# A change to a kernel

A Trainium2 kernel in raw Bass. Each change is traced through the code before it is run; then its result is given, and at the end why.

## The inputs

From the reference program:

~~~python
D_MODEL = 1024
BATCH = 1
SEQ = 256
DEPTH = 1
GLA_HEADS = 4
GLA_DK = 128
GLA_DV = 128
GLA_RANK = 16
GLA_TAU = 16.0
GLA_CHUNK = 16
DIL_PATTERNS = ((128, 1), (512, 4), (2048, 16))
DIL_GROUPS = 3
DIL_HEADS = 4
DIL_DH = 128
DIL_BLOCK = 128
N_GROUPS = 4
EXPERTS_PER_GROUP = 8
N_EXPERTS = N_GROUPS * EXPERTS_PER_GROUP
TOP_K = 2
D_EXPERT = 512
MOE_BLOCK = 128
EPS = 1e-6
GLA_QK_W = GLA_HEADS * GLA_DK
GLA_V_W = GLA_HEADS * GLA_DV
DIL_W = DIL_HEADS * DIL_DH
SPLIT_SIZES = (GLA_QK_W, GLA_QK_W, GLA_V_W, GLA_V_W, GLA_RANK) + (DIL_W,) * (3 * DIL_GROUPS)
IN_COLS = sum(SPLIT_SIZES)
SPLIT_POINTS = tuple(int(v) for v in np.cumsum(SPLIT_SIZES)[:-1])
ALIBI_SLOPES = tuple(2.0 ** (-8.0 * (i + 1) / (DIL_GROUPS * DIL_HEADS)) for i in range(DIL_GROUPS * DIL_HEADS))
DEPTH_2 = 2
HEAD_DIM = 64
A_HEADS = D_MODEL // 256
B_HEADS = D_MODEL // 256
C_HEADS = D_MODEL // 128
A_WIDTH = A_HEADS * HEAD_DIM
B_WIDTH = B_HEADS * HEAD_DIM
C_WIDTH = C_HEADS * HEAD_DIM
def setup_inputs(seed=0):
    out = dict(first_inputs(seed))
    for name, value in second_inputs(seed + 1).items():
        if name != "x":
            out[name + "_2"] = value
    return out
def setup_inputs(seed=0):
    import zlib
    import numpy as np
    out = dict(_drawn_inputs(seed))
    spreads = {}
    factors = {'dil_k_norm_g': 4.219,
     'b_branch_gate': 4.479,
     'b_router_group': 8.0,
     'rw_k_k_2': 4.023,
     'router_b_2': 2.765}
    for name, (base, spread) in spreads.items():
        noise = np.random.default_rng([zlib.crc32(name.encode()), seed]).standard_normal(out[name].shape)
        drawn = base * np.exp(spread * noise) if base else spread * noise
        out[name] = jnp.asarray(drawn.astype(out[name].dtype))
    for name, factor in factors.items():
        out[name] = (out[name] * factor).astype(out[name].dtype)
    return out
~~~

## The kernel

This version passes the check below. Parts that the changes do not touch are left out, as marked.

~~~python
import itertools
from contextlib import ExitStack
import numpy as np
import concourse.bass as bass
from concourse import mybir
F32 = mybir.dt.float32
I32 = mybir.dt.int32
F32R = mybir.dt.float32r
ALU = mybir.AluOpType
ACT = mybir.ActivationFunctionType
AX = mybir.AxisListType.X
P = 128
S = 256
NT = S // P
D = 1024
KC = D // P
EPS = 1e-6
BIG = 1e30
# ... lines 19 to 23 left out
N_GROUPS, PER_GROUP = 4, 8
NE1, DE1 = 32, 512
ZA = 4 * GW + RANK
ZB = 9 * GW
LAYERS = 2
# ... lines 29 to 31 left out
RC = 64
# ... lines 33 to 36 left out
DFF, NE2 = 2816, 8
# ... lines 38 to 42 left out
FB = 256
# ... lines 44 to 47 left out
RAW, HIGH = 9, 5
PIECE = 2048
TOGETHER = 4
# ... lines 51 to 53 left out
        self.flat, self.at = flat, 0
    def take(self, *shape):
        n = int(np.prod(shape))
        view = self.flat[:, self.at:self.at + n]
        self.at += n
        assert self.at <= self.flat.shape[1], (self.at, self.flat.shape)
        if len(shape) == 2:
            return view.rearrange("p (a b) -> p a b", a=shape[0])
        if len(shape) == 3:
            return view.rearrange("p (a b c) -> p a b c", a=shape[0], b=shape[1])
        if len(shape) == 4:
            return view.rearrange("p (a b c d) -> p a b c d", a=shape[0], b=shape[1], c=shape[2])
        return view
class Group:
    def __init__(self, size):
        self.size, self.pieces, self.done, self.high = size, [], {"act": 0, "dve": 0}, None
# ... lines 70 to 73 left out
        self.tile, self.col, self.n, self.off, self.engine, self.evac, self.q = tile, col, n, off, engine, evac, q
def emit(nc, d, out):
    ctx = ExitStack()
    with ctx:
        ctx.enter_context(nc.allow_non_contiguous_dma(reason="small per-feature parameters"))
        def sb(name, shape, dt=F32):
            return ctx.enter_context(nc.sbuf_tensor(name, shape, dt))
        def sem(name):
            return ctx.enter_context(nc.semaphore(name))
        ps = ctx.enter_context(nc.psum_tensor("ps", [P, 8, 512], F32))
# ... lines 84 to 90 left out
        hT, hT_parts = sb_split("hT", [P, KC, S])
        ident = sb("ident", [P, P])
# ... lines 93 to 105 left out
        cmp_neg = sb("cmp_neg", [P, NT, 16])
        desc = sb("desc", [P, 32])
# ... lines 108 to 113 stand in the diff
        dil_gT = sb("dil_gT", [P, 2, DG])
        r1_w = sb("r1_w", [P, KC, 36])
        r1_b = sb("r1_b", [P, 36])
        l_gT = sb("l_gT", [P, 3 * LAYERS, KC])
# ... lines 118 to 120 left out
        r2_b = sb("r2_b", [P, NE2])
# ... lines 122 to 124 left out
        freq = sb("freq", [P, ROPE_HALF])
        cos_t = sb("cos_t", [P, NT, ROPE_HALF])
# ... lines 127 to 133 stand in the diff
        gla_mask = MT.take(P)
# ... lines 135 to 139 left out
        MT.at = TOP = n_arena - 4544
# ... lines 141 to 147 left out
        upper, split, used = sem("upper"), sem("split"), sem("used")
# ... lines 149 to 183 left out
        count_steps("nsa_tensor", {"nsa_q": 1, "nsa_blkT": 1, "nsa_k": 1, "nsa_hidT": 1, "nsa_qr": 1, "nsa_cmp": 1,
                                   "nsa_sc": 1, "nsa_pcturned": 1, "nsa_abT": 1})
# ... lines 186 to 189 left out
        def sig(name):
            name = step_place[name][0] if name in step_place else name
            if name not in sems:
                sems[name] = sem(name)
            return sems[name]
# ... lines 195 to 201 left out
        jobs_of, pieces_of = {}, {}
        def new_piece(copies, group=None):
# ... lines 204 to 215 left out
        def project(name, weight, kc, width, engines, group, first=0, chunked=False):
# ... lines 217 to 279 left out
        moe_before = {"step": 0, "bucket": 0, "group": 0}
        def plan_moe(name, w1, w3, w2, buckets, per_bucket, width, gain_row):
# ... lines 282 to 307 left out
            moe_before["step"] += len(f.plan)
# ... lines 309 to 314 stand in the diff
            f.fills = [f.slots.count(s) for s in range(SLOTS)]
# ... lines 316 to 325 left out
        moe1 = plan_moe("moe1", d["w_gate"][0], d["w_up"][0], d["w_down"][0], N_GROUPS, PER_GROUP, DE1, d["norm2_g"])
        cmp_pieces, group_in, group_out, group_ple = [], [], [], []
        for l in range(LAYERS):
# ... lines 329 to 336 left out
            else:
                moe2 = plan_moe("moe2", d["moe_w1_2"][0], d["moe_w3_2"][0], d["moe_w2_2"][0], NE2, 1, DFF, d["g_ffn_2"][l:l + 1])
# ... lines 339 to 341 left out
        def end_stage(eng, name):
            stage_no[name] += 1
            eng.drain().then_inc(stage_done, 1)
            eng.wait_ge(stage_done, 4 * stage_no[name])
        steps = {"dve": 0, "act": 0}
        def vstep(dve, ins):
            steps["dve"] += 1
            ins.then_inc(dve_step, 1)
            dve.wait_ge(dve_step, steps["dve"])
# ... lines 351 to 403 left out
            def at(self, name, value):
                return self(name), value
# ... lines 406 to 423 left out
        def split_high(act, p):
            act.wait_ge(piece_ready[p.slot], p.ready)
            if p.at >= p.group.size:
                act.wait_ge(used, p.group.pieces[p.at - p.group.size].n + 1)
            act.copy(high_flat(p), raw_flat(p)).then_inc(upper, 1)
        def split_low(dve, p):
            dve.wait_ge(upper, p.k)
            dve.tensor_tensor(raw_flat(p, ring_parts_flat), raw_flat(p), f32(high_flat(p)), ALU.subtract).then_inc(split, 1)
        def split_until(eng, engine, group, n):
            for p in group.pieces[group.done[engine]:n]:
                (split_high if engine == "act" else split_low)(eng, p)
            group.done[engine] = max(group.done[engine], min(n, len(group.pieces)))
        def pe_project(pe, name, xT):
            hi, lo = xT
            jobs = jobs_of[name]
            for p in pieces_of[name]:
                pe.wait_ge(split, p.k)
                a, b = high_of(p, p.width), low_of(p, p.width)
                for j in p.jobs:
                    if p.c0 == 0 and j.q >= 4:
                        e = jobs[j.q - 4]
                        pe.wait_ge(evac_act if e.engine == "act" else evac_dve, e.evac)
# ... lines 446 to 450 left out
                    if j is p.jobs[-1]:
# ... lines 452 to 458 stand in the diff
                    between(i)
                if not p.last:
                    continue
                for j in p.jobs:
# ... lines 463 to 481 stand in the diff
            base = XT_AT[name]
            for b in range(KC // 2):
                if low is None and (engine == "act") != (b % 2 == 0):
                    continue
                eng.wait_ge(sig("xT_psum"), base + 2 * b + 2)
                if low is not None and engine == "dve":
                    eng.wait_ge(sig("xT_upper"), XU_AT[name] + b + 1)
                for c in (2 * b, 2 * b + 1):
# ... lines 490 to 501 left out
                    else:
                        eng.scalar_tensor_tensor(out=low[:, c, :], in0=src, scalar=gain[:, c:c + 1], in1=f32(hT_parts[:, c, :]),
# ... lines 504 to 540 stand in the diff
                end_stage(pool, "gpsimd")
# ... lines 542 to 552 stand in the diff
                end_stage(act, "scalar")
# ... lines 554 to 556 left out
            def pool_(pool):
# ... lines 558 to 575 stand in the diff
            def pool_(pool):
                if pool_more:
                    pool_more(pool)
                end_stage(pool, "gpsimd")
            return pe_, act_, dve_, pool_
# ... lines 581 to 622 left out
        MI.at = NT * D + D
# ... lines 624 to 664 left out
        def masks_dve(dve):
# ... lines 666 to 729 left out
            dve.drain()
# ... lines 731 to 739 left out
        def highs(*starts):
            return [high_parts[:, a - HI_BASE:a - HI_BASE + PIECE] for a in starts]
        group_a.high = highs(spare, 7728, 9776, 11824)
        group_b.high = highs(spare, 11264, 13312, 15360)
# ... lines 744 to 751 stand in the diff
        g_lrT = MA.take(S)
        g_y, g_a, g_b, g_c = [MA.take(GH, S) for _ in range(4)]
# ... lines 754 to 758 left out
        za = MA.take(NT, ZA)
# ... lines 760 to 927 left out
        MB = Arena(arena)
        MB.at = b1_at
        zb = MB.take(NT, ZB)
# ... lines 931 to 1066 left out
        MC = Arena(arena)
        MC.at = b1_at
        c_bias = MC.take(2 * D)
        c_gate = MC.take(NT, 2 * D)
# ... lines 1071 to 1077 stand in the diff
            return dve.tensor_tensor(c_t[:, j.tile, j.col:j.col + j.n], src,
                                     c_gate[:, j.tile, D + j.col:D + j.col + j.n], ALU.mult)
        def residual_copy(dve, j, src):
# ... lines 1081 to 1091 stand in the diff
        assert MR.at <= MR_AT + MR_SIZE
        def router_pe(pe, w, n, f):
# ... lines 1094 to 1097 left out
            pe.wait_ge(sig("routed"), f.number)
# ... lines 1099 to 1103 left out
            for t in range(NT):
                mm = pe.matmul(ps[:, 6, NT * nb:(NT + 1) * nb], ones[:], r_hit[:, t, 0:nb], start=(t == 0), stop=(t == NT - 1))
            mm.then_inc(sig("placed"), 1)
# ... lines 1107 to 1113 stand in the diff
            dve.tensor_scalar(r_place[:, :, 0:nb], r_place[:, :, 0:nb], -1.0, None, ALU.add)
# ... lines 1115 to 1179 stand in the diff
        m_xl = MX.take(NT, D)
        m_xh = MX.take(NT, D)
        MX.at = MR_AT + MR_SIZE
# ... lines 1183 to 1187 left out
        m_gain = arena[:, MX.at:MX.at + D]
# ... lines 1189 to 1196 left out
        MX = Arena(high_parts)
        MX.at = HI_AT - HI_BASE
        m_rows3 = [MX.take(KC, TOGETHER - 1, P) for _ in range(2)]
        m_rows = [(e_hT, e_hT_lo)] + [tuple(a[:, :, q, :] for a in m_rows3) for q in range(TOGETHER - 1)]
        moe1.group.high = moe2.group.high = [MX.take(PIECE) for _ in range(HIGH)]
        MF = Arena(arena)
        MF.at = MR_AT + MR_SIZE
        e_y = MF.take(D)
        assert MF.at <= LOW_2
        MF.at = LOW_2 + KC * S
        f_sg, f_hid = MF.take(2, FB), MF.take(2, FB)
        e_selT = MF.take(S)
        e_gate = MF.take(PER_GROUP)
        MX = Arena(arena_parts)
        MX.at = MF.at
# ... lines 1212 to 1214 left out
        MX = Arena(high_parts)
        MX.at = HI_AT - HI_BASE
# ... lines 1217 to 1219 left out
        MX.at = HI_AT - HI_BASE
        ffn.group.high = [MX.take(PIECE) for _ in range(6)]
# ... lines 1222 to 1231 left out
        def dense_pe(pe, f):
# ... lines 1233 to 1272 left out
            pe.drain().then_inc(sig("ffn_end"), 1)
# ... lines 1274 to 1276 left out
        def dense_act(act, f):
            def hidden(k, t):
                act.wait_ge(sig("ffn_turned"), NT * k + t + 1)
# ... lines 1280 to 1285 stand in the diff
                    if t == 0:
                        split_high(act, f.down[k])
                    if held:
                        hidden(*held)
# ... lines 1290 to 1297 stand in the diff
            act.copy(x[:, 0, :], ps[:, 0:2, :].rearrange("p a b -> p (a b)"))
            end_stage(act, "scalar")
        def dense_dve(dve, f):
            def hidden(k, t):
                dve.wait_ge(sig("ffn_hidT_upper"), NT * k + t + 1)
                flat_hi, flat_lo = [a[:, t].rearrange("p c n -> p (c n)") for a in (x_hidT, x_hidT_lo)]
# ... lines 1304 to 1309 stand in the diff
                    if t == 0:
                        split_low(dve, f.down[k])
                    if held:
                        hidden(*held)
# ... lines 1314 to 1322 stand in the diff
            dve.tensor_copy(x[:, 1, :], ps[:, 2:4, :].rearrange("p a b -> p (a b)"))
# ... lines 1324 to 1334 left out
        def moe_gather(pe, f, m, g):
            pe.wait_ge(*m.at("sel", g + 1))
            for c in range(KC):
                for t in range(NT):
                    dst = ps[:, 5 + c // 4, (c % 4) * P:(c % 4 + 1) * P]
# ... lines 1340 to 1350 left out
        def moe_pe_bucket(pe, f, m, g, last):
            def turn(k):
                pe.wait_ge(*m.at("hid", g * f.steps + k + 1))
                if k == 0:
                    pe.wait_ge(*m.at("added", 4 * g + 3))
# ... lines 1356 to 1481 left out
                dve.tensor_tensor(cols, cols, ps[:, ADD_BANKS[q], :], ALU.add).then_inc(m("added"), 1)
# ... lines 1483 to 1672 left out
        def moe_main_dve(dve, f):
# ... lines 1674 to 1711 left out
                dve.tensor_tensor(cols, cols, ps[:, 5 + q % 3, :], ALU.add).then_inc(sig("moe_added"), 1)
# ... lines 1713 to 1744 left out
# ... lines 1745 to 1755 stand in the diff
            ins.then_inc(sig("moe_xl"), 1)
            end_stage(pool, "gpsimd")
        def moe_split_act(act, f):
            act.wait_ge(sig("moe_xg"), f.number)
            act.copy(m_xh.rearrange("p t n -> p (t n)"), nt_xn.rearrange("p t n -> p (t n)")).then_inc(sig("moe_xh"), 1)
        def moe_gain_act(act, f):
            act.dma_start(m_gain, f.gain_row.to_broadcast([P, D])).then_inc(sig("moe_gain"), 16)
# ... lines 1763 to 1767 left out
        def stage_moe_rest(f):
            m = Pass()
            after, ahead = (group_in[0], 2) if f is moe1 else (group_ple[1], 1)
# ... lines 1771 to 1776 stand in the diff
                    moe_act_pass(act, f, m)
# ... lines 1778 to 1784 stand in the diff
# ... lines 1785 to 1796 left out
# ... lines 1797 to 1805 stand in the diff
            vstep(dve, dve.tensor_copy(small[:, 64:66], pos_i[:]))
            vstep(dve, dve.tensor_tensor(a2, small[:, 64:66].unsqueeze(2).to_broadcast([P, NT, ROPE_HALF]),
# ... lines 1808 to 1827 left out
        def rope_act(act):
# ... lines 1829 to 1831 left out
            act.activation(cos_t[:].rearrange("p t n -> p (t n)"), a, ACT.Sin, scale=0.5).then_inc(sig("rope_sin"), 1)
        MG = Arena(arena)
        MG.at = ml_at
# ... lines 1835 to 1885 left out
        MW.at = ml_at
        HP = BH // 2
# ... lines 1888 to 1922 left out
        def shift_act(act, l):
            act.wait_ge(evac_act, max(j.evac for j in jobs_of[f"in_{l}"][0:4]))
            even = P - 16
            for t in range(NT):
                act.dma_start(w_prev[1:even + 1, t, :], z[0:even, t, ZB0:ZC0]).then_inc(sig("rw_prev"), 16)
            for t in range(NT):
                act.dma_start(w_prev[even + 1:P, t, :].rearrange("p (a n) -> p a n", a=16),
                              z[even:P - 1, t, ZB0:ZC0].rearrange("p (a n) -> p a n", a=16)).then_inc(sig("rw_prev"), 16)
            act.dma_start(w_prev[0:1, 1, :].rearrange("p (a n) -> p a n", a=16),
                          z[P - 1:P, 0, ZB0:ZC0].rearrange("p (a n) -> p a n", a=16)).then_inc(sig("rw_prev"), 16)
# ... lines 1933 to 1944 left out
        def rwkv(l):
            def at(name, k=1):
                return ended(name, k, l)
# ... lines 1948 to 2148 left out
            def dve_(dve):
# ... lines 2150 to 2252 left out
                dve.tensor_scalar(small[:, 16:24], small[:, 0:8], 1.0 / HD, GN_EPS, ALU.mult, ALU.add).then_inc(sig("rw_var"), 1)
# ... lines 2254 to 2260 left out
        MN = Arena(arena)
        MN.at = ml_at
# ... lines 2263 to 2275 left out
        n_sm = [MN.take(4, S) for _ in range(3)]
# ... lines 2277 to 2283 stand in the diff
        GROUPS = [(br, t, g) for br in range(2) for t in range(NT) for g in range(CG)]
# ... lines 2285 to 2287 left out
        def nsa(l):
            def at(name, k, per):
                return ended(name, k, l, per)
            def pe_(pe):
# ... lines 2292 to 2311 left out
                for k, p in enumerate(cmp_pieces[l]):
                    pe.wait_ge(piece_ready[p.slot], p.ready)
# ... lines 2314 to 2558 left out
        MP = Arena(arena)
        MP.at = 8192
        p_gate = MP.take(NT, D)
        p_rows = MP.take(NT, PLE)
        p_t = MP.take(NT, D)
# ... lines 2564 to 2570 stand in the diff
# ... lines 2571 to 2592 left out
        def gates_load(act):
            act.dma_start(c_bias, d["b_branch_gate"].to_broadcast([P, 2 * D])).then_inc(sig("gate_bias"), 16)
        def with_before(stage, act_first=None, dve_first=None, act_last=None):
            pe_, act_, dve_, pool_ = stage
            def act2(act):
                if act_first:
                    act_first(act)
                act_(act)
            def dve2(dve):
                if dve_first:
                    dve_first(dve)
                dve_(dve)
            return pe_, act2, dve2, pool_
        def sum_dve(dve):
            dve.wait_ge(evac_dve, jobs_of["y_att"][-1].evac)
# ... lines 2608 to 2618 stand in the diff
        MO = Arena(arena)
        o_gain = MO.take(D)
        o_y = MO.take(NT, D)
        def final_stage():
# ... lines 2623 to 2645 stand in the diff
            with_before(stage_project("gates", (hT_parts, low_1), dve_copy=gates_copy, act_more=gates_act), act_first=gates_load,
# ... lines 2647 to 2655 left out
            stage_moe_rest(moe1),
# ... lines 2657 to 2664 stand in the diff
# ... lines 2665 to 2676 left out
            def ple_wait(act, l=l):
# ... lines 2678 to 2686 stand in the diff
                              dve_more=(lambda dve: split_until(dve, "dve", group_in[1], 1)) if l == 0 else None),
# ... lines 2688 to 2691 left out
        def _(sp):
# ... lines 2693 to 2695 left out
            for dst, src in P1_LOADS:
                sp.dma_start(dst, src).then_inc(sig("params"), 16)
# ... lines 2698 to 2701 left out
            for l in range(LAYERS):
                pieces = pieces_of[f"in_{l}"]
                if l == 0:
                    stream(sp, pieces[0:6])
                    sp.wait_ge(used, moe1.until)
# ... lines 2707 to 2721 left out
        def _(pe):
# ... lines 2723 to 2755 left out
~~~

## The check

Each version is built for the chip and then run in the instruction-level simulator with its race detector on. The run must end, and the outputs must be finite and agree with the reference within bounds. A version can fail by a data race, a semaphore race, a deadlock, NaN or inf, wrong values, a read of memory that it has not written, or a refusal by the build. The simulator fills memory that was never written with NaN and refuses most reads of bytes that still belong to an earlier tile.

## Change 1, to the kernel above

~~~diff
--- before.py
+++ after.py
@@ -108,6 +108,7 @@
         ones = sb("ones", [P, P])
         small = sb("small", [P, 128])
         gate_w = sb("gate_w", [P, NT, 32])
+        rstd = sb("rstd", [P, NT])
         g1T = sb("g1T", [P, KC])
         g2T = sb("g2T", [P, KC])
         gla_bT = sb("gla_bT", [P, GH])
@@ -127,7 +128,7 @@
         sin_t = sb("sin_t", [P, NT, ROPE_HALF])
         n_arena = (nc.sbuf_bytes_remaining - 512) // 4 // 8 * 8
         arena, arena_parts = sb_split("arena", [P, n_arena])
-        HI_BASE, HI_AT, HI_END = 7728, 10592, 10592 + 2 * (TOGETHER - 1) * KC * P + HIGH * PIECE
+        HI_BASE, HI_AT, HI_END = 7728, 10624, 10624 + 2 * (TOGETHER - 1) * KC * P + HIGH * PIECE
         high_parts = nc.alloc_sbuf_tensor_at("high_parts", [P, HI_END - HI_BASE], F32R, offset=nc.sbuf_base - 4 * (n_arena - HI_BASE))
         MT = Arena(arena)
         MT.at = n_arena - 2048
@@ -309,6 +310,7 @@
             moe_before["bucket"] += buckets
             moe_before["group"] += buckets // TOGETHER
             f.until = order["piece"]
+            f.adds = 4 * moe_before["bucket"]
             f.nb = width // FB
             f.steps = per_bucket * f.nb
             f.slots = [k % SLOTS for k in range(f.steps)]
@@ -452,7 +454,13 @@
                         mm.then_inc(used, 1)
                     elif p.last:
                         mm.then_inc(proj_done, 1)
-        def evacuate(eng, name, engine, copy=None, after=None, between=None):
+        def evacuate(eng, name, engine, copy=None, after=None, between=None, norm=None):
+            if norm is not None:
+                group, n = pieces_of[name][0].group, NORMS.index(norm)
+                split_until(eng, engine, group, 2)
+                norm_squares_act(eng) if engine == "act" else norm_mean_dve(eng, n)
+                split_until(eng, engine, group, 3)
+                norm_root_act(eng, n) if engine == "act" else norm_inverse_dve(eng, n)
             for i, p in enumerate(pieces_of[name]):
                 split_until(eng, engine, p.group, p.at + p.group.size)
                 if between:
@@ -463,19 +471,18 @@
                     if j.engine == engine:
                         if after and j.q == after[0]:
                             after[1](eng)
+                        if norm is not None and j.q == 0:
+                            eng.wait_ge(sig("rstd"), n + 1)
                         eng.wait_ge(*j.done)
                         copy(j, ps[:, j.q % 4, 0:j.n]).then_inc(evac_act if engine == "act" else evac_dve, 1)
         nt_xn = arena[:, 0:NT * D].rearrange("p (t n) -> p t n", t=NT)
         nt_sq = arena[:, NT * D:NT * D + D]
-        def pe_transpose_x(pe, src, kc, n, ready, value):
-            pe.wait_ge(ready, value)
-            for c in range(kc):
+        def pe_turn_x(pe, src):
+            for c in range(KC):
                 for t in range(NT):
                     mm = pe.transpose(ps[:, c // 2, (c % 2) * S + t * P:(c % 2) * S + (t + 1) * P],
-                                      src[:, t, c::kc], ident[:])
+                                      src[:, t, c::KC], ident[:])
                 mm.then_inc(sig("xT_psum"), 1)
-        def pe_norm(pe, n):
-            pe_transpose_x(pe, nt_xn, KC, n, sig("norm_xn"), n + 1)
         LOW_1, LOW_2 = n_arena - 4096, 5680
         low_1, low_2 = [arena_parts[:, a:a + KC * S].rearrange("p (c s) -> p c s", c=KC) for a in (LOW_1, LOW_2)]
         def evac_norm(eng, engine, name, gain, low):
@@ -504,37 +511,35 @@
                                                  op0=ALU.mult, op1=ALU.subtract)
                 if low is not None and engine == "act":
                     ins.then_inc(sig("xT_upper"), 1)
-        def act_norm_stats(act, n):
+        def norm_squares_act(act):
             for t in range(NT):
                 ins = act.activation(nt_sq, x[:, t, :], ACT.Square, accum_out=small[:, t:t + 1])
                 if t + 1 < NT:
                     astep(act, ins)
             ins.then_inc(sig("norm_sq"), 1)
+        def norm_root_act(act, n):
             act.wait_ge(sig("norm_ms"), n + 1)
             act.activation(small[:, 4:6], small[:, 2:4], ACT.Sqrt).then_inc(sig("norm_rt"), 1)
-        def dve_norm_scale(dve, n, dst):
+        def norm_mean_dve(dve, n):
             dve.wait_ge(sig("norm_sq"), n + 1)
             dve.tensor_scalar(small[:, 2:4], small[:, 0:2], 1.0 / D, EPS, ALU.mult, ALU.add).then_inc(sig("norm_ms"), 1)
+        def norm_inverse_dve(dve, n):
             dve.wait_ge(sig("norm_rt"), n + 1)
-            vstep(dve, dve.reciprocal(small[:, 6:8], small[:, 4:6]))
-            for t in range(NT):
-                ins = dve.tensor_scalar(dst[:, t, :], x[:, t, :], small[:, 6 + t:7 + t], None, ALU.mult)
-            return ins
+            dve.reciprocal(rstd[:], small[:, 4:6]).then_inc(sig("rstd"), 1)
         XT_ORDER = ["n1", "ym", "n2"] + [f"{k}{l}" for l in range(LAYERS) for k in ("mix", "ffn", "ple")]
         XT_AT = {name: KC * k for k, name in enumerate(XT_ORDER)}
         XU_AT = {name: KC // 2 * k for k, name in enumerate(n for n in XT_ORDER if n not in ("n2", "ffn1"))}
         NORMS = ["n1", "n2"] + [f"{k}{l}" for l in range(LAYERS) for k in ("mix", "ffn", "ple")] + ["final"]
-        def stage_norm(name, gain, low=None):
-            n = NORMS.index(name)
+        def stage_norm(name, gain, low=None, pe_first=None):
             def pe_(pe):
-                pe_norm(pe, n)
+                if pe_first:
+                    pe_first(pe)
+                pe_turn_x(pe, x)
                 end_stage(pe, "tensor")
             def act_(act):
-                act_norm_stats(act, n)
                 evac_norm(act, "act", name, gain, low)
                 end_stage(act, "scalar")
             def dve_(dve):
-                dve_norm_scale(dve, n, nt_xn).then_inc(sig("norm_xn"), 1)
                 evac_norm(dve, "dve", name, gain, low)
                 end_stage(dve, "vector")
             def pool_(pool):
@@ -542,11 +547,7 @@
             return pe_, act_, dve_, pool_
         def stage_turn(name, src, low):
             def pe_(pe):
-                for c in range(KC):
-                    for t in range(NT):
-                        mm = pe.transpose(ps[:, c // 2, (c % 2) * S + t * P:(c % 2) * S + (t + 1) * P],
-                                          src[:, t, c::KC], ident[:])
-                    mm.then_inc(sig("xT_psum"), 1)
+                pe_turn_x(pe, src)
                 end_stage(pe, "tensor")
             def act_(act):
                 evac_norm(act, "act", name, None, low)
@@ -558,18 +559,18 @@
                 end_stage(pool, "gpsimd")
             return pe_, act_, dve_, pool_
         def stage_project(name, xT, act_copy=None, dve_copy=None, act_more=None, dve_more=None, act_after=None, pool_more=None,
-                          dve_between=None):
+                          dve_between=None, norm=None):
             def pe_(pe):
                 pe_project(pe, name, xT)
                 end_stage(pe, "tensor")
             def act_(act):
-                evacuate(act, name, "act", lambda j, src: act_copy(act, j, src), act_after)
+                evacuate(act, name, "act", lambda j, src: act_copy(act, j, src), act_after, norm=norm)
                 if act_more:
                     act_more(act)
                 end_stage(act, "scalar")
             def dve_(dve):
                 evacuate(dve, name, "dve", lambda j, src: dve_copy(dve, j, src),
-                         between=(lambda i: dve_between(dve, i)) if dve_between else None)
+                         between=(lambda i: dve_between(dve, i)) if dve_between else None, norm=norm)
                 if dve_more:
                     dve_more(dve)
                 end_stage(dve, "vector")
@@ -744,8 +745,8 @@
         group_c.high = highs(spare, spare - PIECE, 12288, 14336)
         for l in range(LAYERS):
             group_in[l].high = highs(13872, 11824, 9776, 7728)
-            group_out[l].high = highs(20984, 7728, 9776, 11824)
-            group_ple[l].high = highs(20984, 14400, 16448, 18496)
+            group_out[l].high = highs(TOP - PIECE, 7728, 9776, 11824)
+            group_ple[l].high = highs(TOP - PIECE, 14400, 16448, 18496)
         MA = Arena(arena)
         MA.at = b1_at
         g_qT, g_kT = MA.take(GH, S), MA.take(GH, S)
@@ -1071,7 +1072,8 @@
         c_y = MC.take(NT, D)
         c_t = MC.take(NT, D)
         def gates_copy(dve, j, src):
-            return dve.tensor_tensor(c_gate[:, j.tile, j.col:j.col + j.n], src, c_bias[:, j.col:j.col + j.n], ALU.add)
+            return dve.scalar_tensor_tensor(out=c_gate[:, j.tile, j.col:j.col + j.n], in0=src, scalar=rstd[:, j.tile:j.tile + 1],
+                                            in1=c_bias[:, j.col:j.col + j.n], op0=ALU.mult, op1=ALU.add)
         def y_gla_copy(dve, j, src):
             return dve.tensor_tensor(c_y[:, j.tile, j.col:j.col + j.n], src, c_gate[:, j.tile, j.col:j.col + j.n], ALU.mult)
         def y_att_copy(dve, j, src):
@@ -1081,11 +1083,12 @@
             cols = x[:, j.tile, j.col:j.col + j.n]
             return dve.tensor_tensor(cols, cols, src, ALU.add)
         MR = Arena(arena)
-        MR_AT, MR_SIZE = 2 * NT * D, 320
+        MR_AT, MR_SIZE = 2 * NT * D, 352
         MR.at = MR_AT
         r_log = MR.take(NT, 36)
-        r_gs, r_oh1, r_oh2, r_em = MR.take(N_GROUPS), MR.take(32), MR.take(32), MR.take(32)
-        r_c = MR.take(16)
+        r_gs = MR.take(NT, N_GROUPS)
+        r_oh1, r_oh2, r_em = [MR.take(NT, 32) for _ in range(3)]
+        r_c = MR.take(16, NT)
         r_hit = MR.take(NT, NE2)
         r_place = MR.take(NT, NE2)
         r_count = MR.take(NE2)
@@ -1107,7 +1110,6 @@
             end_stage(pe, "tensor")
         def place_dve(dve, f):
             nb = f.buckets
-            dve.drain().then_inc(sig("routed"), 1)
             dve.wait_ge(sig("placed"), f.number)
             upto = ps[:, 6, 0:NT * nb].rearrange("p (t n) -> p t n", t=NT)
             vstep(dve, dve.tensor_tensor(r_place[:, :, 0:nb], upto, r_hit[:, :, 0:nb], ALU.mult))
@@ -1115,65 +1117,98 @@
             vstep(dve, dve.tensor_reduce(r_count[:, 0:1], ps[:, 6, NT * nb:(NT + 1) * nb], AX, ALU.max))
             c = 0 if f.name == "moe1" else 1
             dve.tensor_copy(most[:, c:c + 1], r_count[:, 0:1]).then_inc(sig("counted"), 1)
+        def along(v, n):
+            return v.unsqueeze(2).to_broadcast([P, NT, n])
         def first_max(dve, v, n, mx, tie, hot):
             vstep(dve, dve.tensor_reduce(mx, v, AX, ALU.max))
-            vstep(dve, dve.tensor_scalar(hot, v, mx, None, ALU.is_equal))
-            vstep(dve, dve.tensor_tensor(hot, hot, desc[:, 32 - n:32], ALU.mult))
+            vstep(dve, dve.tensor_tensor(hot, v, along(mx, n), ALU.is_equal))
+            vstep(dve, dve.tensor_tensor(hot, hot, desc[:, 32 - n:32].unsqueeze(1).to_broadcast([P, NT, n]), ALU.mult))
             vstep(dve, dve.tensor_reduce(tie, hot, AX, ALU.max))
-            vstep(dve, dve.tensor_scalar(hot, hot, tie, None, ALU.is_equal))
-        def top_two(dve, v, n, gate, scale, turn):
-            first_max(dve, v, n, r_c[:, 0:1], r_c[:, 1:2], r_oh1[:, 0:n])
-            vstep(dve, dve.scalar_tensor_tensor(out=v, in0=r_oh1[:, 0:n], scalar=-4 * BIG, in1=v, op0=ALU.mult, op1=ALU.add))
-            first_max(dve, v, n, r_c[:, 2:3], r_c[:, 3:4], r_oh2[:, 0:n])
-            dve.tensor_tensor(r_c[:, 4:5], r_c[:, 2:3], r_c[:, 0:1], ALU.subtract).then_inc(sig("router_gap"), 1)
+            return dve.tensor_tensor(hot, hot, along(tie, n), ALU.is_equal)
+        def top_two(dve, v, n, gate, turn, chosen=None):
+            oh1, oh2 = r_oh1[:, :, 0:n], r_oh2[:, :, 0:n]
+            vstep(dve, first_max(dve, v, n, r_c[:, 0], r_c[:, 1], oh1))
+            vstep(dve, dve.scalar_tensor_tensor(out=v, in0=oh1, scalar=-4 * BIG, in1=v, op0=ALU.mult, op1=ALU.add))
+            second = first_max(dve, v, n, r_c[:, 2], r_c[:, 3], oh2)
+            vstep(dve, second)
+            dve.tensor_tensor(r_c[:, 4], r_c[:, 2], r_c[:, 0], ALU.subtract).then_inc(sig("router_gap"), 1)
+            if chosen:
+                chosen()
             dve.wait_ge(sig("router_exp"), turn)
-            vstep(dve, dve.tensor_scalar(r_c[:, 6:7], r_c[:, 5:6], 1.0, None, ALU.add))
-            vstep(dve, dve.reciprocal(r_c[:, 7:8], r_c[:, 6:7]))
-            if scale is not None:
-                vstep(dve, dve.tensor_tensor(r_c[:, 7:8], r_c[:, 7:8], scale, ALU.mult))
-            vstep(dve, dve.tensor_tensor(r_c[:, 8:9], r_c[:, 7:8], r_c[:, 5:6], ALU.mult))
-            vstep(dve, dve.tensor_scalar(gate, r_oh1[:, 0:n], r_c[:, 7:8], None, ALU.mult))
-            vstep(dve, dve.scalar_tensor_tensor(out=gate, in0=r_oh2[:, 0:n], scalar=r_c[:, 8:9], in1=gate, op0=ALU.mult, op1=ALU.add))
+            vstep(dve, dve.tensor_scalar(r_c[:, 6], r_c[:, 5], 1.0, None, ALU.add))
+            vstep(dve, dve.reciprocal(r_c[:, 7], r_c[:, 6]))
+        def two_gates(dve, n, gate):
+            oh1, oh2 = r_oh1[:, :, 0:n], r_oh2[:, :, 0:n]
+            vstep(dve, dve.tensor_tensor(r_c[:, 8], r_c[:, 7], r_c[:, 5], ALU.mult))
+            dve.tensor_tensor(gate, oh1, along(r_c[:, 7], n), ALU.mult)
+            vstep(dve, dve.tensor_tensor(oh2, oh2, along(r_c[:, 8], n), ALU.mult))
+            vstep(dve, dve.tensor_tensor(gate, gate, oh2, ALU.add))
+        def logits_dve(dve, n, bias):
+            for t in range(NT):
+                ins = dve.scalar_tensor_tensor(out=r_log[:, t, 0:n], in0=ps[:, 4 + t, 0:n], scalar=rstd[:, t:t + 1], in1=bias,
+                                               op0=ALU.mult, op1=ALU.add)
+            return ins
+        def router_norm_dve(dve, name):
+            n = NORMS.index(name)
+            norm_mean_dve(dve, n)
+            norm_inverse_dve(dve, n)
+            dve.wait_ge(sig("rstd"), n + 1)
+        def router_norm_act(act, name):
+            norm_squares_act(act)
+            norm_root_act(act, NORMS.index(name))
         def router1_act(act):
+            router_norm_act(act, "n2")
             moe_split_act(act, moe1)
+            act.wait_ge(sig("router_group"), 1)
             for t in range(NT):
-                act.wait_ge(sig("router_group"), t + 1)
-                act.activation(r_gs, r_log[:, t, 0:N_GROUPS], ACT.Exp, bias=r_c[:, 9:10], accum_out=r_c[:, 10:11])\
-                    .then_inc(sig("router_gexp"), 1)
-                act.wait_ge(sig("router_gap"), t + 1)
-                act.activation(r_c[:, 5:6], r_c[:, 4:5], ACT.Exp).then_inc(sig("router_exp"), 1)
+                ins = act.activation(r_gs[:, t], r_log[:, t, 0:N_GROUPS], ACT.Exp, bias=r_c[:, 9, t:t + 1], accum_out=r_c[:, 10, t:t + 1])
+            ins.then_inc(sig("router_gexp"), 1)
+            act.wait_ge(sig("router_gap"), 1)
+            act.activation(r_c[:, 5], r_c[:, 4], ACT.Exp).then_inc(sig("router_exp"), 1)
             end_stage(act, "scalar")
         def router1_dve(dve):
+            router_norm_dve(dve, "n2")
+            moe_split_dve(dve, moe1)
             dve.wait_ge(sig("router_logits"), 1)
+            vstep(dve, logits_dve(dve, 36, r1_b[:]))
+            groups, hot = r_log[:, :, 0:N_GROUPS], r_hit[:, :, 0:N_GROUPS]
+            vstep(dve, first_max(dve, groups, N_GROUPS, r_c[:, 11], r_c[:, 12], hot))
+            dve.drain().then_inc(sig("routed"), 1)
+            dve.tensor_scalar(r_c[:, 9], r_c[:, 11], -1.0, None, ALU.mult).then_inc(sig("router_group"), 1)
+            off = r_oh2[:, :, 0:N_GROUPS]
+            vstep(dve, dve.tensor_scalar(off, hot, BIG, -BIG, ALU.mult, ALU.add))
             for t in range(NT):
-                lg = r_log[:, t]
-                vstep(dve, dve.tensor_tensor(lg, ps[:, 4 + t, 0:36], r1_b[:], ALU.add))
-                hot = r_oh2[:, 0:N_GROUPS]
-                first_max(dve, lg[:, 0:N_GROUPS], N_GROUPS, r_c[:, 11:12], r_c[:, 12:13], hot)
-                dve.tensor_copy(r_hit[:, t, 0:N_GROUPS], hot)
-                dve.tensor_scalar(r_c[:, 9:10], r_c[:, 11:12], -1.0, None, ALU.mult).then_inc(sig("router_group"), 1)
-                e8 = lg[:, N_GROUPS:36].rearrange("p (g k) -> p g k", g=N_GROUPS)
-                m8 = r_em.rearrange("p (g k) -> p g k", g=N_GROUPS)
-                vstep(dve, dve.tensor_tensor(m8, e8, hot.unsqueeze(2).to_broadcast([P, N_GROUPS, PER_GROUP]), ALU.mult))
-                vstep(dve, dve.tensor_scalar(hot, hot, BIG, -BIG, ALU.mult, ALU.add))
-                vstep(dve, dve.tensor_tensor(m8, m8, hot.unsqueeze(2).to_broadcast([P, N_GROUPS, PER_GROUP]), ALU.add))
-                dve.wait_ge(sig("router_gexp"), t + 1)
-                vstep(dve, dve.reciprocal(r_c[:, 13:14], r_c[:, 10:11]))
-                top_two(dve, r_em, NE1, gate_w[:, t, :], r_c[:, 13:14], t + 1)
+                e8 = r_log[:, t, N_GROUPS:36].rearrange("p (g k) -> p g k", g=N_GROUPS)
+                m8 = r_em[:, t].rearrange("p (g k) -> p g k", g=N_GROUPS)
+                ins = dve.tensor_tensor(m8, e8, hot[:, t].unsqueeze(2).to_broadcast([P, N_GROUPS, PER_GROUP]), ALU.mult)
+            vstep(dve, ins)
+            for t in range(NT):
+                m8 = r_em[:, t].rearrange("p (g k) -> p g k", g=N_GROUPS)
+                ins = dve.tensor_tensor(m8, m8, off[:, t].unsqueeze(2).to_broadcast([P, N_GROUPS, PER_GROUP]), ALU.add)
+            vstep(dve, ins)
+            top_two(dve, r_em, NE1, gate_w[:], 1)
+            dve.wait_ge(sig("router_gexp"), 1)
+            vstep(dve, dve.reciprocal(r_c[:, 13], r_c[:, 10]))
+            vstep(dve, dve.tensor_tensor(r_c[:, 7], r_c[:, 7], r_c[:, 13], ALU.mult))
+            two_gates(dve, NE1, gate_w[:])
             place_dve(dve, moe1)
             end_stage(dve, "vector")
         def router2_act(act):
+            router_norm_act(act, "ffn1")
             moe_split_act(act, moe2)
-            for t in range(NT):
-                act.wait_ge(sig("router_gap"), NT + t + 1)
-                act.activation(r_c[:, 5:6], r_c[:, 4:5], ACT.Exp).then_inc(sig("router_exp"), 1)
+            act.wait_ge(sig("router_gap"), 2)
+            act.activation(r_c[:, 5], r_c[:, 4], ACT.Exp).then_inc(sig("router_exp"), 1)
             end_stage(act, "scalar")
         def router2_dve(dve):
+            router_norm_dve(dve, "ffn1")
+            moe_split_dve(dve, moe2)
             dve.wait_ge(sig("router_logits"), 2)
-            for t in range(NT):
-                vstep(dve, dve.tensor_tensor(r_log[:, t, 0:NE2], ps[:, 4 + t, 0:NE2], r2_b[:], ALU.add))
-                top_two(dve, r_log[:, t, 0:NE2], NE2, gate_w[:, t, 0:NE2], None, NT + t + 1)
-                vstep(dve, dve.tensor_tensor(r_hit[:, t, :], r_oh1[:, 0:NE2], r_oh2[:, 0:NE2], ALU.add))
+            vstep(dve, logits_dve(dve, NE2, r2_b[:]))
+            def chosen():
+                vstep(dve, dve.tensor_tensor(r_hit, r_oh1[:, :, 0:NE2], r_oh2[:, :, 0:NE2], ALU.add))
+                dve.drain().then_inc(sig("routed"), 1)
+            top_two(dve, r_log[:, :, 0:NE2], NE2, gate_w[:, :, 0:NE2], 2, chosen)
+            two_gates(dve, NE2, gate_w[:, :, 0:NE2])
             place_dve(dve, moe2)
             end_stage(dve, "vector")
         MX = Arena(arena_parts)
@@ -1280,6 +1315,7 @@
                 act.copy(x_hidT[:, t].rearrange("p c n -> p (c n)"), ps[:, 6 + t, 0:FB]).then_inc(sig("ffn_hidT_upper"), 1)
             for p in f.up[0]:
                 split_high(act, p)
+            norm_squares_act(act)
             held = None
             for k in range(f.steps):
                 for t in range(NT):
@@ -1290,8 +1326,11 @@
                     held = (k, t)
                     if k + 1 < f.steps:
                         split_high(act, f.up[k + 1][t])
+                    if k == 0 and t == 0:
+                        norm_root_act(act, NORMS.index("ffn0"))
+                        act.wait_ge(sig("rstd"), NORMS.index("ffn0") + 1)
                     act.wait_ge(*gu_done(f, k, t))
-                    act.activation(f_sg[:, t, :], ps[:, 4 + t, 0:FB], ACT.Silu).then_inc(sig("ffn_silu"), 1)
+                    act.activation(f_sg[:, t, :], ps[:, 4 + t, 0:FB], ACT.Silu, scale=rstd[:, t:t + 1]).then_inc(sig("ffn_silu"), 1)
             hidden(*held)
             split_until(act, "act", group_ple[0], 1)
             act.wait_ge(sig("ffn_end"), 1)
@@ -1304,6 +1343,7 @@
                 dve.tensor_tensor(flat_lo, ps[:, 6 + t, 0:FB], f32(flat_hi), ALU.subtract).then_inc(sig("ffn_hidT"), 1)
             for p in f.up[0]:
                 split_low(dve, p)
+            norm_mean_dve(dve, NORMS.index("ffn0"))
             held = None
             for k in range(f.steps):
                 for t in range(NT):
@@ -1314,9 +1354,11 @@
                     held = (k, t)
                     if k + 1 < f.steps:
                         split_low(dve, f.up[k + 1][t])
+                    if k == 0 and t == 0:
+                        norm_inverse_dve(dve, NORMS.index("ffn0"))
                     dve.wait_ge(sig("ffn_silu"), NT * k + t + 1)
-                    dve.tensor_tensor(f_hid[:, t, :], ps[:, 4 + t, FB:2 * FB], f_sg[:, t, :], ALU.mult)\
-                        .then_inc(sig("ffn_hid"), 1)
+                    dve.scalar_tensor_tensor(out=f_hid[:, t, :], in0=ps[:, 4 + t, FB:2 * FB], scalar=rstd[:, t:t + 1],
+                                             in1=f_sg[:, t, :], op0=ALU.mult, op1=ALU.mult).then_inc(sig("ffn_hid"), 1)
             hidden(*held)
             split_until(dve, "dve", group_ple[0], 1)
             dve.wait_ge(sig("ffn_end"), 1)
@@ -1745,11 +1787,13 @@
             result(held)
             for q in range(4):
                 add(f.buckets - 1, q)
+        def moe_split_dve(dve, f):
+            dve.wait_ge(sig("moe_gain"), 16 * f.number)
+            for t in range(NT):
+                ins = dve.scalar_tensor_tensor(out=nt_xn[:, t, :], in0=x[:, t, :], scalar=rstd[:, t:t + 1], in1=m_gain,
+                                               op0=ALU.mult, op1=ALU.mult)
+            ins.then_inc(sig("moe_xg"), 1)
         def moe_split_pool(pool, f):
-            pool.wait_ge(sig("moe_gain"), 16 * f.number)
-            for t in range(NT):
-                ins = pool.tensor_tensor(nt_xn[:, t, :], nt_xn[:, t, :], m_gain, ALU.mult)
-            ins.then_inc(sig("moe_xg"), 1)
             pool.wait_ge(sig("moe_xh"), f.number)
             for t in range(NT):
                 ins = pool.tensor_tensor(m_xl[:, t, :], nt_xn[:, t, :], f32(m_xh[:, t, :]), ALU.subtract)
@@ -1771,6 +1815,7 @@
             def pe_(pe):
                 with overfull(pe, f):
                     moe_pe_pass(pe, f, m)
+                    pe.wait_ge(*m.at("added", 4 * f.buckets + 4))
                 pe.end_ifs()
             def act_(act):
                 with overfull(act, f):
@@ -1778,7 +1823,7 @@
                     act.wait_ge(*m.at("added", 4 * f.buckets + 4))
                 act.end_ifs()
                 split_until(act, "act", after, ahead)
-                act.wait_ge(sig("moe_added"), 4 * (f.base["bucket"] + f.buckets))
+                act.wait_ge(sig("moe_added"), f.adds)
             def dve_(dve):
                 with overfull(dve, f):
                     dve.tensor_scalar(r_place[:, :, 0:f.buckets], r_place[:, :, 0:f.buckets], -float(P), None, ALU.add).then_inc(m("shifted"), 1)
@@ -1797,9 +1842,7 @@
         ycat = ML.take(NT, D)
         ml_at = ML.at
         def z_copy_act(act, j, src):
-            return act.copy(z[:, j.tile, j.col:j.col + j.n], src)
-        def z_copy_dve(dve, j, src):
-            return dve.tensor_copy(z[:, j.tile, j.col:j.col + j.n], src)
+            return act.mul(z[:, j.tile, j.col:j.col + j.n], src, rstd[:, j.tile:j.tile + 1])
         def rope_dve(dve):
             a, b = small[:, 32:48], small[:, 48:64]
             a2, b2 = [v.rearrange("p (t n) -> p t n", t=NT) for v in (a, b)]
@@ -2277,7 +2320,7 @@
         n_pT = [MN.take(2, 4, P) for _ in range(2)]
         n_mx, n_den, n_rd = [MN.take(8 * 4) for _ in range(3)]
         n_gate = MN.take(NT, 3 * CH)
-        assert MN.at <= 20984
+        assert MN.at <= TOP - PIECE
         n_qr = z[:, :, 512:1024]
         n_k2 = hT_flat[:, 0:NT * 2 * CG * 2 * HD].rearrange("p (t k g s n) -> p t k g s n", t=NT, k=2, g=CG, s=2)
         n_kc2 = z[:, :, 0:512].rearrange("p t (k g s n) -> p t k g s n", k=2, g=CG, s=2)
@@ -2564,7 +2607,7 @@
         p_rowsT, p_rowsT_lo = [arena_parts[:, MP.at + k * 512:MP.at + (k + 1) * 512].rearrange("p (c s) -> p c s", c=PLE // P)
                                for k in range(2)]
         def ple_gate_act(act, j, src):
-            return act.activation(p_gate[:, j.tile, j.col:j.col + j.n], src, ACT.Sigmoid)
+            return act.activation(p_gate[:, j.tile, j.col:j.col + j.n], src, ACT.Sigmoid, scale=rstd[:, j.tile:j.tile + 1])
         def ple_turn(l):
             def pe_(pe):
                 for c in range(PLE // P):
@@ -2608,11 +2651,9 @@
             for t in range(NT):
                 dve.tensor_tensor(c_y[:, t, :], c_y[:, t, :], c_t[:, t, :], ALU.add)
         def za_copy(act, j, src):
-            return act.copy(za[:, j.tile, j.col:j.col + j.n], src)
+            return act.mul(za[:, j.tile, j.col:j.col + j.n], src, rstd[:, j.tile:j.tile + 1])
         def zb_copy_act(act, j, src):
-            return act.copy(zb[:, j.tile, j.col:j.col + j.n], src)
-        def zb_copy_dve(dve, j, src):
-            return dve.tensor_copy(zb[:, j.tile, j.col:j.col + j.n], src)
+            return act.mul(zb[:, j.tile, j.col:j.col + j.n], src, rstd[:, j.tile:j.tile + 1])
         def params_wait(act):
             act.wait_ge(sig("params"), 16 * len(P1_LOADS))
             rope_act(act)
@@ -2623,23 +2664,27 @@
             n = NORMS.index("final")
             def act_(act):
                 act.dma_start(o_gain, d["g_final_2"].rearrange("(a n) -> a n", a=1).to_broadcast([P, D])).then_inc(sig("final_gain"), 16)
-                act_norm_stats(act, n)
+                norm_squares_act(act)
+                norm_root_act(act, n)
                 act.wait_ge(sig("final_out"), 1)
                 act.dma_start(out[0].rearrange("(t p) n -> p t n", p=P), o_y).then_inc(sig("stored"), 16)
                 act.wait_ge(sig("stored"), 16)
                 end_stage(act, "scalar")
             def dve_(dve):
-                vstep(dve, dve_norm_scale(dve, n, o_y))
+                norm_mean_dve(dve, n)
+                norm_inverse_dve(dve, n)
                 dve.wait_ge(sig("final_gain"), 16)
+                dve.wait_ge(sig("rstd"), n + 1)
                 for t in range(NT):
-                    ins = dve.tensor_tensor(o_y[:, t, :], o_y[:, t, :], o_gain, ALU.mult)
+                    ins = dve.scalar_tensor_tensor(out=o_y[:, t, :], in0=x[:, t, :], scalar=rstd[:, t:t + 1], in1=o_gain,
+                                                   op0=ALU.mult, op1=ALU.mult)
                 ins.then_inc(sig("final_out"), 1)
                 end_stage(dve, "vector")
             return (lambda pe: end_stage(pe, "tensor")), act_, dve_, idle_pool
         stages = [
             (setup_pe, setup_act, setup_dve, setup_pool),
             stage_norm("n1", g1T, low_1),
-            stage_project("in_a", (hT_parts, low_1), za_copy, act_more=params_wait, dve_more=masks_last, dve_between=masks_between),
+            stage_project("in_a", (hT_parts, low_1), za_copy, act_more=params_wait, dve_more=masks_last, dve_between=masks_between, norm="n1"),
             (gla_pe, gla_act, gla_dve, gla_pool),
             stage_project("in_b", (hT_parts, low_1), zb_copy_act),
             (dil_pe, dil_act, dil_dve, idle_pool),
@@ -2657,8 +2702,9 @@
         ]
         for l in range(LAYERS):
             stages += [
-                stage_norm(f"mix{l}", l_gT[:, 3 * l:3 * l + 1, :].rearrange("p a c -> p (a c)"), low_2),
-                with_before(stage_project(f"in_{l}", (hT_parts, low_2), z_copy_act, act_after=(5, lambda act, l=l: shift_act(act, l)),
+                stage_norm(f"mix{l}", l_gT[:, 3 * l:3 * l + 1, :].rearrange("p a c -> p (a c)"), low_2,
+                           pe_first=None if l else lambda pe: pe.wait_ge(sig("moe_added"), moe1.adds)),
+                with_before(stage_project(f"in_{l}", (hT_parts, low_2), z_copy_act, act_after=(5, lambda act, l=l: shift_act(act, l)), norm=f"mix{l}",
                                           pool_more=lambda pool, l=l: mix_pool(pool, l)),
                             dve_first=rest_clear_dve if l == 0 else None),
                 gating(l),
@@ -2678,9 +2724,10 @@
                 act.wait_ge(sig("ple_rows"), 16 * (l + 1))
             stages += [stage_dense(ffn)] if l == 0 else [stage_moe(moe2), stage_moe_rest(moe2)]
             stages += [
-                with_before(stage_norm(f"ple{l}", l_gT[:, 3 * l + 2:3 * l + 3, :].rearrange("p a c -> p (a c)"), low_2),
+                with_before(stage_norm(f"ple{l}", l_gT[:, 3 * l + 2:3 * l + 3, :].rearrange("p a c -> p (a c)"), low_2,
+                                       pe_first=(lambda pe: pe.wait_ge(sig("moe_added"), moe2.adds)) if l else None),
                             act_first=ple_load),
-                stage_project(f"ple_g{l}", (hT_parts, low_2), ple_gate_act, act_more=ple_wait),
+                stage_project(f"ple_g{l}", (hT_parts, low_2), ple_gate_act, act_more=ple_wait, norm=f"ple{l}"),
                 ple_turn(l),
                 stage_project(f"ple_p{l}", (p_rowsT, p_rowsT_lo), dve_copy=ple_copy,
                               act_more=(lambda act: split_until(act, "act", group_in[1], 1)) if l == 0 else None,
~~~

### Trace

1. Hunks in order.
- `rstd` [P,2] is added, so `n_arena` shrinks slightly. `HI_AT` moves 10592→10624. `f.adds` is added.
- `evacuate(norm=)` runs the statistics inside a projection. `pe_turn_x` replaces `pe_transpose_x`/`pe_norm`. The norm helpers are split, and `stage_norm` turns raw `x`.
- `highs(20984...)` becomes `TOP - PIECE`. `gates_copy` scales by `rstd`.
- Router: `MR_SIZE` 352, scratch gains NT, both tiles go in one pass, and `routed` fires earlier.
- Dense: statistics inside the stage, with `rstd` in the Silu and the product.
- MoE: the gain product moves Pool→DVE, and PE gets waits on `added` and `moe_added`.
- z, za, zb, ple and final copies scale by `rstd`.

2. Is the algebra kept? Old input was (x·rstd)·gain, then W. The new hT is x·gain, and `rstd` is per row, so it multiplies each output row. za, zb, z, gates, ple gate and logits each carry one factor. Dense has Silu(rstd·g) and rstd·up·sg. MoE rows use x·rstd·m_gain. in_b and gates carry no `norm=`, but the printed code next rewrites `rstd` at n2. Values hold for the printed consumers. The body of `gating(l)` is left out.

3. Do the norm counters match? NORMS is n1,n2,mix0,ffn0,ple0,mix1,ffn1,ple1,final. The carriers are in_a, router1, in_0, dense, ple_g0, in_1, router2, ple_g1, final: the same order, each raising `norm_sq`, `norm_ms`, `norm_rt` and `rstd` once. For n1 the `rstd` wait is 1, for ffn0 it is 4, for final 9. Every wait is reachable and exact.

4. Can `evacuate` deadlock? ACT: highs to 2, squares, high 3, wait `norm_ms`, root. DVE: lows to 2 (need `upper` from ACT's first part), wait `norm_sq`, mean, low 3 (its high follows the squares), wait `norm_rt`, inverse. Groups have four highs, and piece indices 0..2 are below 4, so `used` is not needed. No cycle.

5. Who waits for `rstd` at the first copy? `if norm is not None and j.q == 0` guards only the engine owning job 0. The three norm projections supply only an ACT copy, so job 0 and all later jobs are ACT's. The wait precedes the first `act.mul`, and queue order carries it to the rest. gates reads `rstd` on DVE after stage barriers.

6. `nt_sq` is arena 2048..3072. Does ACT's scratch hit live bytes in its new stages? Both squares write it, with `astep` between them. In the routers `m_xh` covers 2048..4096, but ACT writes it only after `norm_ms`, hence after both squares. ple buffers start at 8192, dense scratch at 7728, `low_2` at 5680. If z overlaps, ACT writes it only after the `rstd` wait. `mix_pool` and `rest_clear_dve` bodies are left out, so their placement cannot be checked.

7. PE reads `x` early. Previously it waited for `norm_xn`. Except after the MoE stages, the previous stage's writers now reach it through `drain().then_inc(stage_done)` and all engines' wait on 4·n. After the MoE passes it waits `moe_added`: `f.adds` is 4·4=16 for moe1 and 4·12=48 for moe2, the old expression provided `f.base` is the count before the addition. The new PE wait `added >= 4*buckets+4` is the value ACT already waits for. It stands after `moe_pe_pass`, so PE withholds nothing. Banks 0..3 have their old readers behind the same barrier or, after the MoE passes, behind these waits.

8. Router space: r_log 72, r_gs 8, three of 64 make 192, r_c 32, r_hit 16, r_place 16, r_count 8. The sum is 344 ≤ 352. `MR_AT + 352` = 4448, and `e_y` ends at 5472 ≤ 5680. HI_END is 10624+6144+10240 = 27008.

9. Arena: if 20984 was the old `TOP - PIECE`, the old `n_arena` was 27576, and a 32-byte loss gives 27568, leaving HI_END inside. `MN.at` is left out, so the tightened assert cannot be totalled. ffn highs are six from 10624: slot 4 ends at 20864 and slot 5 at 22912. The ple first high near 20976 therefore meets slot 5 alone. Does that clash? With eleven steps of three pieces, the last index is 32, in slot 2. Slot 5 last holds index 29, a piece of step 9 if pieces alternate up, up, down. The ple split follows the last `hidden`, which waits for step 10's `ffn_turned`; the order of step 9's down product against it lies in left-out PE lines. The shift brings no new slot into the overlap.

10. Router1 on DVE: logits (`vstep` on the second, queue order covering the first), `first_max` into `r_hit`, `vstep`, drain→`routed`. PE then reads `r_hit`, and nothing rewrites it. `off` is 0 or -BIG in `r_oh2`; the last reader of `off` is closed by `vstep(dve, ins)` before the second `first_max` overwrites it. ACT waits `router_group` 1, reads r_c 9, writes r_gs and r_c 10; DVE reads r_c 10 after `router_gexp` 1. `router_gap` and `router_exp` use 1, then 2.

11. `two_gates`: r_c 8 is stepped. The gate product and `oh2` product are independent, the second is stepped, and then the sum reads both. DVE queue order covers the first. In router2 `chosen` reads `oh1`,`oh2` with a `vstep` before `two_gates` changes `oh2`. `top_two` changes `r_log`, which router2's ACT does not read.

12. Split handoff: DVE waits `moe_gain` and its own `rstd`, writes `nt_xn`, raises `moe_xg`. ACT copies to `m_xh` and raises `moe_xh`. Pool writes `m_xl`, in place over `nt_xn` at 0..2048, only after that wait. ACT's `router_group` wait comes after its `moe_xg` wait, and DVE raises `moe_xg` before waiting for logits, so no cycle.

13. Dense: ACT squares, high down[0], high up[1][0], root, wait `rstd`. DVE mean, the matching lows, inverse, then wait `ffn_silu`. Silu follows ACT's `rstd` wait, so the DVE scalar read is ordered through ACT. Six highs exceed the piece indices used there.

14. Operands: `scalar_tensor_tensor` has one PSUM tensor and an SBUF in1 with a [P,1] scalar, which the PSUM page's one-PSUM-input rule allows. ACTIVATE takes a [128,1] scale by the ScalarE page. That `act.mul` accepts a [P,1] AP is not shown directly; it is the same scale operand. The broadcast views from `along` and of `desc` are [P,2,n].

15. Weighing: no printed line gives a race, cycle or overflow. The riskiest new access is PE turning raw `x` right after the MoE stages, closed by `pe.wait_ge(sig("moe_added"), moe1.adds)` plus, in the overfull pass, the new wait on `added`. What remains is left-out placement (`MN.at`, `mix_pool`) and any left-out user of normalised hT. The forecast is a pass.

Verdict before the run: it passes the check (chance of passing: 80 in 100).

### Result

The version passed the check. It also gave the right result on a Trainium2 chip.

## Why change 1 passed

A near version failed with a data race:

~~~text
RaceCondition: Single-core race (core 0)
WRITE(high_parts_52) without proper synchronization with prior op WRITE(arena) that updates layer_params to 336, but this WRITE only waited on layer_params >= 320. The prior op is SDMA packets on HWDGE queue of SP (qSPDynamicHW) engines 0,1,2,3,4,5,6,7,8,9,10,11,12,13,14,15 (#292 on engine 0).
Prior Instruction I-918 :  SP DMACopy wait:S[nsa_tensor]>=6 out=[dt.float32@arena_set+23024:[[27568, 128], [1, 1024]]] in=[dt.float32@in_rw_mu_2_set+1024:[[0, 128], [1, 1024]]] queue=qSPDynamicHW mode=Copy oob_is_err=True cce_op=AluOpType.bypass single_packet=False ant_dge_precooked=True  update:S[layer_params]+=16
[cut]
~~~

From that version to this one:

~~~diff
--- before.py
+++ after.py
@@ -746,6 +746,6 @@
         for l in range(LAYERS):
             group_in[l].high = highs(13872, 11824, 9776, 7728)
-            group_out[l].high = highs(20984, 7728, 9776, 11824)
-            group_ple[l].high = highs(20984, 14400, 16448, 18496)
+            group_out[l].high = highs(TOP - PIECE, 7728, 9776, 11824)
+            group_ple[l].high = highs(TOP - PIECE, 14400, 16448, 18496)
         MA = Arena(arena)
         MA.at = b1_at
@@ -2321,5 +2321,5 @@
         n_mx, n_den, n_rd = [MN.take(8 * 4) for _ in range(3)]
         n_gate = MN.take(NT, 3 * CH)
-        assert MN.at <= 20984
+        assert MN.at <= TOP - PIECE
         n_qr = z[:, :, 512:1024]
         n_k2 = hT_flat[:, 0:NT * 2 * CG * 2 * HD].rearrange("p (t k g s n) -> p t k g s n", t=NT, k=2, g=CG, s=2)
~~~

The fragile spot is a fixed column beside a region that moves with `n_arena`. Adding `rstd = sb("rstd", [P, NT])` shrinks the arena. The message shows a row of 27568 floats, so `TOP = n_arena - 4544` is 23024, exactly where I-918 writes (`arena_set+23024`, 1024 floats, from `in_rw_mu_2`).

The near version kept `highs(20984, ...)`. With `PIECE = 2048` that buffer ends at 23032, eight floats inside the DMA's target. A write through `high_parts` had waited only for `layer_params >= 320`, while I-918 raises it to 336: a write-write race. The message prints no second instruction, so the writer is likely the high copy of a `group_out` or `group_ple` piece in that first slot.

`highs(TOP - PIECE, ...)` starts at 20976 and ends at 23024, flush with the parameters. If the earlier arena had 27576 floats, its `TOP - PIECE` was 20984, so the constant fitted there; that size is inferred from the code, not printed. `assert MN.at <= TOP - PIECE` ties the NSA buffers below to the same edge. The need for no overlap or a sufficient wait follows from the addresses and the race message.

The trace in hindsight. The forecast was right, but step 9 reached the deciding place only in part. It derived 27568 and the eight-float shift from a guessed old size, and the message confirms the row length. It tested 20976 only against the ffn highs below, and never formed 20984 + 2048 = 23032 against `TOP` = 23024, the layer parameters' start. Step 15 then named the raw `x` transpose as riskiest, closed by `moe_added`. The pass settles for the simulator the doubts about `MN.at`, `mix_pool`, step 9's down product and step 14's `act.mul` with a [P,1] scale; all four rested on left-out lines or builder behaviour. Step 7's count of 16 and 48 recounts correctly: `f.adds` is taken after the bucket total grows.

To carry over. When a change adds an SBUF tensor ahead of an arena sized from the remaining bytes, recompute every fixed column against the regions placed from the arena's end, adding the buffer's length. Check the upper neighbour as well as the lower one.
